# A change to a kernel

A Trainium2 kernel in Tile. Each change is traced through the code before it is run; then its result is given, and at the end why.

## The reference

~~~python
import jax, jax.numpy as jnp
from jax import lax
import numpy as np
D_MODEL = 1024
BATCH = 1
SEQ = 512
DEPTH = 2
GRID_W = 64
CHUNK = 128
Q_BLOCK = 128
N_HEADS = 8
N_KV_HEADS = 2
HEAD_DIM = 64
GQA_GROUP = N_HEADS // N_KV_HEADS
ATTN_WIDTH = N_HEADS * HEAD_DIM
KV_WIDTH = N_KV_HEADS * HEAD_DIM
SG_HEADS = 8
SG_HEAD_DIM = 64
SG_WIDTH = SG_HEADS * SG_HEAD_DIM
MIX_WIDTH = ATTN_WIDTH + SG_WIDTH
IN_WIDTH = ATTN_WIDTH + 2 * KV_WIDTH + 2 * SG_WIDTH
D_FF = 2816
CONV_W = 3
ROPE_THETA = 10000.0
EPS = 1e-6
kernel_name = "hybrid_gmlp_gqa_axialrope_convffn"
def rms_norm(x, g):
    xf = x.astype(jnp.float32)
    y = xf * lax.rsqrt(jnp.mean(xf * xf, axis=-1, keepdims=True) + EPS)
    return (y * g.astype(jnp.float32)).astype(x.dtype)
def axial_rope_tables(seq_len):
    rows = seq_len // GRID_W
    row = jnp.repeat(jnp.arange(rows, dtype=jnp.float32), GRID_W)
    col = jnp.tile(jnp.arange(GRID_W, dtype=jnp.float32), rows)
    axis_dim = HEAD_DIM // 2
    inv_freq = 1.0 / (ROPE_THETA ** (jnp.arange(0, axis_dim, 2, dtype=jnp.float32) / axis_dim))
    ang_r = row[:, None] * inv_freq[None, :]
    ang_c = col[:, None] * inv_freq[None, :]
    return jnp.cos(ang_r), jnp.sin(ang_r), jnp.cos(ang_c), jnp.sin(ang_c)
def rotate(x, cos, sin):
    n = x.shape[-1] // 2
    x1, x2 = x[..., :n], x[..., n:]
    c = cos[None, :, None, :].astype(x.dtype)
    s = sin[None, :, None, :].astype(x.dtype)
    return jnp.concatenate([x1 * c - x2 * s, x2 * c + x1 * s], axis=-1)
def axial_rope(x, tables):
    cr, sr, cc, sc = tables
    half = HEAD_DIM // 2
    return jnp.concatenate([rotate(x[..., :half], cr, sr), rotate(x[..., half:], cc, sc)], axis=-1)
def gqa_attention(q, k, v):
    b, s, _, dh = q.shape
    nblk = s // Q_BLOCK
    qb = q.reshape(b, nblk, Q_BLOCK, N_KV_HEADS, GQA_GROUP, dh)
    qb = jnp.moveaxis(qb, 1, 0)
    scale = HEAD_DIM ** -0.5
    def one_block(qblk):
        sc = jnp.einsum('bqkgd,bskd->bkgqs', qblk, k).astype(jnp.float32) * scale
        p = jax.nn.softmax(sc, axis=-1).astype(v.dtype)
        return jnp.einsum('bkgqs,bskd->bqkgd', p, v)
    o = lax.map(one_block, qb)
    return jnp.moveaxis(o, 0, 1).reshape(b, s, ATTN_WIDTH)
def spatial_gating(u, vv, sg_norm_g, sg_w, sg_b):
    b, s, _ = u.shape
    nc = s // CHUNK
    vv = rms_norm(vv.reshape(b, s, SG_HEADS, SG_HEAD_DIM), sg_norm_g)
    vv = vv.reshape(b, nc, CHUNK, SG_HEADS, SG_HEAD_DIM)
    mixed = jnp.einsum('hpq,bnqhd->bnphd', sg_w, vv) + sg_b.T[:, :, None]
    out = u.reshape(b, nc, CHUNK, SG_HEADS, SG_HEAD_DIM) * mixed
    return out.reshape(b, s, SG_WIDTH)
def depthwise_conv(h, w, bias):
    c = h.shape[-1]
    y = lax.conv_general_dilated(h, w[:, None, :].astype(h.dtype), window_strides=(1,),
                                 padding=[(CONV_W // 2, CONV_W // 2)],
                                 dimension_numbers=('NWC', 'WIO', 'NWC'),
                                 feature_group_count=c)
    return y + bias
def setup_inputs(seed: int = 0) -> dict:
    key = jax.random.key(seed)
    ks = jax.random.split(key, 17)
    f32 = jnp.float32
    nrm = lambda k, shape, scale: jax.random.normal(k, shape, f32) * scale
    gain = lambda k, shape: 1.0 + 0.05 * jax.random.normal(k, shape, f32)
    return {
        "x": jax.random.normal(ks[0], (BATCH, SEQ, D_MODEL), f32),
        "attn_norm_g": gain(ks[1], (DEPTH, D_MODEL)),
        "w_in": nrm(ks[2], (DEPTH, D_MODEL, IN_WIDTH), D_MODEL ** -0.5),
        "q_norm_g": gain(ks[3], (DEPTH, HEAD_DIM)),
        "k_norm_g": gain(ks[4], (DEPTH, HEAD_DIM)),
        "sg_norm_g": gain(ks[5], (DEPTH, SG_HEADS, SG_HEAD_DIM)),
        "sg_w": nrm(ks[6], (DEPTH, SG_HEADS, CHUNK, CHUNK), 0.5 * CHUNK ** -0.5),
        "sg_b": gain(ks[7], (DEPTH, SG_HEADS, CHUNK)),
        "attn_out_g": gain(ks[8], (DEPTH, ATTN_WIDTH)),
        "sg_out_g": gain(ks[9], (DEPTH, SG_WIDTH)),
        "w_o": nrm(ks[10], (DEPTH, MIX_WIDTH, D_MODEL), MIX_WIDTH ** -0.5),
        "ffn_norm_g": gain(ks[11], (DEPTH, D_MODEL)),
        "w_up": nrm(ks[12], (DEPTH, D_MODEL, 2 * D_FF), D_MODEL ** -0.5),
        "conv_w": nrm(ks[13], (DEPTH, CONV_W, 2 * D_FF), CONV_W ** -0.5),
        "conv_b": nrm(ks[14], (DEPTH, 2 * D_FF), 0.02),
        "w_down": nrm(ks[15], (DEPTH, D_FF, D_MODEL), D_FF ** -0.5),
    }
def reference(x, attn_norm_g, w_in, q_norm_g, k_norm_g, sg_norm_g, sg_w, sg_b,
              attn_out_g, sg_out_g, w_o, ffn_norm_g, w_up, conv_w, conv_b, w_down):
    b, s, _ = x.shape
    tables = axial_rope_tables(s)
    split_at = [ATTN_WIDTH, ATTN_WIDTH + KV_WIDTH, ATTN_WIDTH + 2 * KV_WIDTH,
                ATTN_WIDTH + 2 * KV_WIDTH + SG_WIDTH]
    for i in range(DEPTH):
        h = rms_norm(x, attn_norm_g[i])
        proj = h @ w_in[i]
        q, k, v, u, vv = jnp.split(proj, split_at, axis=-1)
        q = rms_norm(q.reshape(b, s, N_HEADS, HEAD_DIM), q_norm_g[i])
        k = rms_norm(k.reshape(b, s, N_KV_HEADS, HEAD_DIM), k_norm_g[i])
        v = v.reshape(b, s, N_KV_HEADS, HEAD_DIM)
        q = axial_rope(q, tables)
        k = axial_rope(k, tables)
        attn_o = gqa_attention(q, k, v)
        sg_o = spatial_gating(jax.nn.gelu(u), jax.nn.gelu(vv),
                              sg_norm_g[i], sg_w[i], sg_b[i])
        merged = jnp.concatenate([rms_norm(attn_o, attn_out_g[i]),
                                  rms_norm(sg_o, sg_out_g[i])], axis=-1)
        x = x + merged @ w_o[i]
        h = rms_norm(x, ffn_norm_g[i]) @ w_up[i]
        h = depthwise_conv(h, conv_w[i], conv_b[i])
        gate, up = jnp.split(h, 2, axis=-1)
        x = x + (jax.nn.silu(gate) * up) @ w_down[i]
    return x
_drawn_inputs = setup_inputs
def setup_inputs(seed=0):
    import zlib
    import numpy as np
    out = dict(_drawn_inputs(seed))
    spreads = {}
    factors = {'sg_norm_g': 3.57, 'conv_b': 3.65}
    for name, (base, spread) in spreads.items():
        noise = np.random.default_rng([zlib.crc32(name.encode()), seed]).standard_normal(out[name].shape)
        drawn = base * np.exp(spread * noise) if base else spread * noise
        out[name] = __import__('jax').numpy.asarray(drawn.astype(out[name].dtype))
    for name, factor in factors.items():
        out[name] = (out[name] * factor).astype(out[name].dtype)
    return out
~~~

## The kernel

This version passes the check below. Parts that the changes do not touch are left out, as marked.

~~~python
from contextlib import ExitStack
import numpy as np
import concourse.bass as bass
import concourse.tile as tile
from concourse import mybir
from concourse.masks import make_identity
from concourse._compat import with_exitstack
F32 = mybir.dt.float32
F32R = mybir.dt.float32r
I32 = mybir.dt.int32
AF = mybir.ActivationFunctionType
ALU = mybir.AluOpType
AX = mybir.AxisListType
P = 128
S = 512
D = 1024
KT = D // P
NT = S // P
DEPTH = 2
HD = 64
NH = 8
NKV = 2
DFF = 2816
NCT = DFF // P
EPS = 1e-6
GROUPS = [8, 8, 4, 2]
GCOLS = [256, 256, 512, 1024]
RAW_BUFS, SPL_BUFS, K8_BUFS, K2_BUFS = 4, 6, 8, 25
AHEAD_LOAD, AHEAD_SPLIT = 6, 3
PROG_AT = """
U00 U01 U02 U03 U10 U12 U13 U20 U11 K U21 Q0 U22 U23 Q1 U30 U31 U32 U33 G0
# ... lines 32 to 39 left out
PK_AN, PK_FN, PK_AO, PK_SO, PK_SB, PK_CW, PK_CB, PK_N = 0, 8, 16, 20, 24, 32, 32 + 3 * 2 * NCT, 32 + 4 * 2 * NCT
IN_W = {"vv": 512, "a1": 512, "u": 512, "a2": 256}
IN_K = {"vv": 2, "a1": 2, "u": 2, "a2": 4}
def ffn_order():
    order = []
    ng = len(GROUPS)
    for g in range(ng):
        lo = sum(GROUPS[:g])
        for j in range(lo, lo + GROUPS[g]):
            order.append(("up", j))
            if g > 0 and j == lo + 1 and g < ng - 1:
                order.append(("dn", g - 1))
    order.append(("dn", ng - 2))
    order.append(("dn", ng - 1))
    return order
def chunk_plan():
    plan = []
    for l in range(DEPTH):
# ... lines 58 to 61 left out
        for nm in ("so", "ao"):
            plan += [((nm, l, c, i), 1024) for c in range(2) for i in range(2)]
        for kind, i in ffn_order():
            if kind == "up":
                plan += [(("up", l, i, h), 1024) for h in range(2)]
            else:
                n, w = GROUPS[i], GCOLS[i]
                plan += [(("dn", l, i, q, h), n * w // 2) for q in range(D // w) for h in range(2)]
    return plan
PLAN = chunk_plan()
CH = 1024
class WStream:
    def __init__(self, nc, wdram, raw_pool, split_pool, ahead_load, ahead_split):
        self.nc, self.w = nc, wdram
        self.raw_pool, self.split_pool = raw_pool, split_pool
        self.al, self.as_ = ahead_load, ahead_split
        self.offs = []
        o = 0
        for _, n in PLAN:
            self.offs.append(o)
            o += n
        self.raw, self.spl = {}, {}
        self.loaded = self.split = self.pos = 0
    def chunk(self, i):
        o, n = self.offs[i] * P, PLAN[i][1]
        return self.w[o:o + n * P].rearrange("(p n) -> p n", p=P)
    def load_to(self, n):
        while self.loaded < min(n, len(PLAN)):
            i = self.loaded
            n_el = PLAN[i][1]
            t = self.raw_pool.tile([P, CH], F32, name="wraw")
            self.nc.sync.dma_start(out=t[:, 0:n_el], in_=self.chunk(i))
            self.raw[i] = t
            self.loaded += 1
    def split_to(self, n):
        nc = self.nc
        while self.split < min(n, len(PLAN)):
            i = self.split
            key, n_el = PLAN[i]
            raw = self.raw.pop(i)
            t = self.split_pool.tile([P, 2, CH], F32R, name="wspl")
            pieces = 2 if i == 0 or pool_lo(key) else 1
            st = n_el // pieces
            for a in range(0, n_el, st):
                e = slice(a, a + st)
                nc.scalar.activation(out=t[:, 0, e], in_=raw[:, e], func=AF.Copy)
                lo = nc.gpsimd if pool_lo(key) else nc.vector
                lo.tensor_tensor(out=t[:, 1, e], in0=raw[:, e], in1=t[:, 0, e].bitcast(F32), op=ALU.subtract)
            self.spl[i] = t
            self.split += 1
    def advance(self):
        self.load_to(self.pos + 1 + self.as_)
        self.split_to(self.pos + 1 + self.as_)
        self.load_to(self.pos + 1 + self.al)
    def next(self, key):
        i = self.pos
        assert PLAN[i][0] == key, (PLAN[i][0], key)
        self.advance()
        self.pos += 1
        return self.spl.pop(i)
def pool_lo(key):
    return key[0] in POOL_LO
ROPE_ENG = (0, 0)
WARM = 8
POOL_LO = ("u", "a2", "so", "ao")
@with_exitstack
def trunk_kernel(ctx: ExitStack, tc: tile.TileContext, xT, wts, pk, gq, rope, out):
    nc = tc.nc
    V, A, G, T = nc.vector, nc.scalar, nc.gpsimd, nc.tensor
    const = ctx.enter_context(tc.tile_pool(name="const", bufs=1))
    xp = ctx.enter_context(tc.tile_pool(name="xp", bufs=1))
    rawp = ctx.enter_context(tc.tile_pool(name="rawp", bufs=RAW_BUFS))
    splp = ctx.enter_context(tc.tile_pool(name="splp", bufs=SPL_BUFS))
    k8p = ctx.enter_context(tc.tile_pool(name="k8p", bufs=K8_BUFS))
    k2p = ctx.enter_context(tc.tile_pool(name="k2p", bufs=K2_BUFS))
    tiny = ctx.enter_context(tc.tile_pool(name="tiny", bufs=1))
    psp = ctx.enter_context(tc.tile_pool(name="psp", bufs=8, space=bass.MemoryType.PSUM))
    def k2(name="k2", dt=F32):
        return k2p.tile([P, 512], dt, tag="k2", name=name)
    def k8(name="k8", dt=F32):
        return k8p.tile([P, 4, 512], dt, tag="k8", name=name)
    def ps(name="ps"):
        return psp.tile([P, 512], F32, tag="ps", name=name)
    def tn(n, name, dt=F32):
        return tiny.tile([P, n], dt, tag=f"tiny_{name}_{n}", name=name)
    ones = const.tile([P, P], F32, name="ones")
    V.memset(ones, 1.0)
    ones_r = const.tile([P, P], F32R, name="ones_r")
    G.tensor_copy(out=ones_r, in_=ones)
    warm = const.tile([P, 1], F32, name="warm")
    V.memset(warm, 0.0)
    A.activation(out=warm, in_=warm, func=AF.Gelu_apprx_tanh)
    x_sb = [xp.tile([P, 512], F32, name=f"x{d}") for d in range(KT)]
    ws = WStream(nc, wts, rawp, splp, ahead_load=AHEAD_LOAD, ahead_split=AHEAD_SPLIT)
    pk0 = const.tile([P, KT], F32, name="pk0")
    nc.scalar.dma_start(out=pk0, in_=pk[:, 0, PK_AN:PK_AN + KT])
    n0 = PLAN[0][1]
    raw0 = rawp.tile([P, CH], F32, name="wraw")
# ... lines 160 to 162 left out
    ws.raw[0] = raw0
    ws.loaded = 1
# ... lines 165 to 168 left out
    ident = const.tile([P, P], F32, name="ident")
# ... lines 170 to 173 left out
    pk_sb = const.tile([P, DEPTH, PK_N], F32, name="pk_sb")
    nc.sync.dma_start(out=pk_sb, in_=pk)
    def rsqrt(v, y, n, name):
        t = tn(n, name + "t", I32)
        a = tn(n, name + "a")
        V.tensor_scalar(out=t, in0=v.bitcast(I32), scalar1=1, scalar2=None, op0=ALU.logical_shift_right)
        V.tensor_scalar(out=y.bitcast(I32), in0=t, scalar1=-1, scalar2=0x5F3759DF, op0=ALU.mult, op1=ALU.add)
        for _ in range(3):
            V.tensor_tensor(out=a, in0=y, in1=y, op=ALU.mult)
            V.scalar_tensor_tensor(out=a, in0=a, scalar=-0.5, in1=v, op0=ALU.mult, op1=ALU.mult)
            V.scalar_tensor_tensor(out=y, in0=a, scalar=1.5, in1=y, op0=ALU.add, op1=ALU.mult)
    def sq_accumulate(acc, src, first):
        if first:
            A.activation(out=acc, in_=src, func=AF.Square)
# ... lines 188 to 191 left out
    def row_rsqrt(acc, width, name):
        bank = ps()
        for b in range(NT):
            T.matmul(bank[:, b:b + 1], lhsT=acc[:, b * P:(b + 1) * P], rhs=ones[:, 0:1], start=(b == 0), stop=(b == NT - 1))
        v = tn(NT, name + "v")
        V.tensor_scalar(out=v, in0=bank[:, 0:NT], scalar1=1.0 / width, scalar2=EPS, op0=ALU.mult, op1=ALU.add)
        r = tn(NT, name + "r")
        rsqrt(v, r, NT, name)
        return r
    def row_broadcast(r):
        rh, rl = tn(NT, "rh", F32R), tn(NT, "rl")
        V.tensor_copy(out=rh, in_=r)
        V.tensor_tensor(out=rl, in0=r, in1=rh.bitcast(F32), op=ALU.subtract)
        bank = ps()
        for i, part in enumerate((rh.bitcast(F32), rl)):
            diag = k2("diag", F32R).rearrange("p (b j) -> p b j", b=NT)
            V.tensor_tensor(out=diag, in0=ident.unsqueeze(1).to_broadcast([P, NT, P]),
                            in1=part.unsqueeze(2).to_broadcast([P, NT, P]), op=ALU.mult)
            T.matmul(bank, lhsT=ones_r, rhs=diag, start=(i == 0), stop=(i == 1))
        rb = k2("rb")
        A.activation(out=rb, in_=bank, func=AF.Copy)
        return rb
    def split_x(d, gcol):
        hi, lo = k2("xh", F32R), k2("xl", F32R)
        A.activation(out=hi, in_=x_sb[d], func=AF.Copy, scale=gcol)
        V.scalar_tensor_tensor(out=lo, in0=x_sb[d], scalar=gcol, in1=hi.bitcast(F32), op0=ALU.mult, op1=ALU.subtract)
        return hi, lo
    def mm3(out, lh, ll, rh, rl, start, stop):
        T.matmul(out, lhsT=lh, rhs=rh, start=start, stop=False)
        T.matmul(out, lhsT=lh, rhs=rl, start=False, stop=False)
        T.matmul(out, lhsT=ll, rhs=rh, start=False, stop=stop)
    xs = [None] * KT
    sqacc = None
    for l in range(DEPTH):
        def col(o):
            return pk_sb[:, l, o:o + 1]
        if l == 0:
# ... lines 229 to 238 left out
        gq_sb = const.tile([P, P], F32, name="gq_sb")
        tc.keep_in_program_order(nc.sync.dma_start(out=gq_sb, in_=gq[l, 0:P].partition_broadcast(P)))
        sgn_bc = k2("sgn")
# ... lines 242 to 244 left out
        tab = const.tile([P, 4, NT, HD], F32, name="tab")
        for i, (g0, c) in enumerate(((0, 1.0), (64, -0.125))):
# ... lines 247 to 250 left out
            for hf in range(2):
                for sw in range(2):
                    o, s_ = hf * 32 + sw * 16, hf * 32 + (1 - sw) * 16
                    G.tensor_tensor(out=tab[:, 2 * i + 1, :, o:o + 16], in0=rope_sb[:, 1, :, o:o + 16],
                                    in1=gsl[:, s_:s_ + 16].unsqueeze(1).to_broadcast([P, NT, 16]), op=ALU.mult)
        def in_group(nm, korder, hooks=None):
            width = IN_W[nm]
            banks = [ps(f"{nm}_{b}") for b in range(NT)]
            for c in range(4):
                w = ws.next((nm, l, c))
                wv = w[:, :, 0:2 * width].rearrange("p t (k n) -> p t k n", k=2)
                if korder:
                    seq = [(k, b) for k in range(2) for b in range(NT)]
                else:
                    seq = [(k, b) for b in range(NT) for k in range(2)]
                if korder and c == 0:
                    hi, lo = xs[0]
                    for lt, rt, first in ((hi, 0, True), (lo, 0, False), (hi, 1, False)):
                        for b in range(NT):
                            T.matmul(banks[b][:, 0:width], lhsT=lt[:, b * P:(b + 1) * P], rhs=wv[:, rt, 0], start=first, stop=False)
                    seq = seq[NT:]
                for k, b in seq:
                    kt = c * 2 + k
                    hi, lo = xs[kt]
                    sl = slice(b * P, (b + 1) * P)
                    mm3(banks[b][:, 0:width], hi[:, sl], lo[:, sl], wv[:, 0, k], wv[:, 1, k], kt == 0, kt == KT - 1)
                if hooks and c in hooks:
                    hooks[c]()
            return banks
        def qk_stat(ssq, bank, b, nh):
            sq = k2("sq")
            A.activation(out=sq[:, 0:nh * HD], in_=bank[:, 0:nh * HD], func=AF.Square)
            V.reduce_sum(out=ssq[:, b * nh:(b + 1) * nh], in_=sq[:, 0:nh * HD].rearrange("p (h d) -> p h d", h=nh), axis=AX.X)
        def qk_norm(ssq, banks, nh, name):
            s3 = ssq.rearrange("p (b h) -> p b h", b=NT)
            V.tensor_tensor(out=s3, in0=s3, in1=r2.unsqueeze(2).to_broadcast([P, NT, nh]), op=ALU.mult)
# ... lines 287 to 297 left out
        def rope_pair(eng, qn, h0, ti):
            src = qn[:, :, h0 * HD:(h0 + 2) * HD].rearrange("p b (h d) -> p b h d", h=2)
            rot, tmp = k2("rot"), k2("rtmp")
            r4 = rot.rearrange("p (b h d) -> p b h d", b=NT, h=2)
            t4 = tmp.rearrange("p (b h d) -> p b h d", b=NT, h=2)
            eng.tensor_tensor(out=r4, in0=src, in1=tab[:, 2 * ti].unsqueeze(2).to_broadcast([P, NT, 2, HD]), op=ALU.mult)
            for hf in range(2):
                for sw in range(2):
                    o, s_ = hf * 32 + sw * 16, hf * 32 + (1 - sw) * 16
                    eng.tensor_tensor(out=t4[:, :, :, o:o + 16], in0=src[:, :, :, s_:s_ + 16],
                                      in1=tab[:, 2 * ti + 1, :, o:o + 16].unsqueeze(2).to_broadcast([P, NT, 2, 16]), op=ALU.mult)
            eng.tensor_tensor(out=rot, in0=rot, in1=tmp, op=ALU.add)
            return rot
        def transpose4(rot):
            bank = ps("tr")
            for b in range(NT):
                T.transpose(bank[:, b * P:(b + 1) * P], rot[:, b * P:(b + 1) * P], ident)
            return bank
        lohalf, hihalf = slice(0, 64), slice(64, 128)
        qt = [None, None]
        qs = [None] * NH
        def q_stacks(pi, bank):
            for par in range(2):
                h = 2 * pi + par
                if h % 4 == 0:
                    qt[h // 4] = k8("qs", F32R)
                a, o = (lohalf, hihalf) if par == 0 else (hihalf, lohalf)
                st = qt[h // 4][:, h % 4]
                A.activation(out=st[a], in_=bank[a], func=AF.Copy)
                V.tensor_tensor(out=st[o], in0=bank[a], in1=st[a].bitcast(F32), op=ALU.subtract)
                qs[h] = st
        def k_stacks(bank):
            kt_ = k8("kk", F32R)
            res = []
            for par in range(2):
                a, o = (lohalf, hihalf) if par == 0 else (hihalf, lohalf)
                kh, kl = kt_[:, 2 * par], kt_[:, 2 * par + 1]
                for d_ in (a, o):
                    A.activation(out=kh[d_], in_=bank[a], func=AF.Copy)
                    V.tensor_tensor(out=kl[d_], in0=bank[a], in1=kh[a].bitcast(F32), op=ALU.subtract)
                res.append((kh, kl))
            return res
        vvx, kk, rots = {}, [], {}
        def vv_stat():
            vvg = vvx["g"]
            ss = tn(NT * NH, "ssv")
            for b in range(NT):
                sq = k2("sq")
                A.activation(out=sq, in_=vvg[:, b], func=AF.Square)
                V.reduce_sum(out=ss[:, b * NH:(b + 1) * NH], in_=sq.rearrange("p (h d) -> p h d", h=NH), axis=AX.X)
            V.tensor_scalar(out=ss, in0=ss, scalar1=1.0 / HD, scalar2=EPS, op0=ALU.mult, op1=ALU.add)
            vvx["r"] = tn(NT * NH, "rsv")
            rsqrt(ss, vvx["r"], NT * NH, "sv")
            vvx["h"], vvx["l"] = k8("vh", F32R), k8("vl", F32R)
        def vv_norm(b):
            vvg, rs, vh, vl = vvx["g"], vvx["r"], vvx["h"], vvx["l"]
            V.tensor_tensor(out=vvg[:, b].rearrange("p (h d) -> p h d", h=NH), in0=vvg[:, b].rearrange("p (h d) -> p h d", h=NH),
                            in1=rs[:, b * NH:(b + 1) * NH].unsqueeze(2).to_broadcast([P, NH, HD]), op=ALU.mult)
            G.tensor_tensor(out=vvg[:, b], in0=vvg[:, b], in1=sgn_bc, op=ALU.mult)
            A.activation(out=vh[:, b], in_=vvg[:, b], func=AF.Copy)
            V.tensor_tensor(out=vl[:, b], in0=vvg[:, b], in1=vh[:, b].bitcast(F32), op=ALU.subtract)
        ab = in_group("a1", True)
        r = row_rsqrt(sqacc, D, "rx")
        r2 = tn(NT, "r2")
        V.tensor_tensor(out=r2, in0=r, in1=r, op=ALU.mult)
# ... lines 363 to 366 left out
        vs = const.tile([P, NKV, NT, P], F32R, name="vs")
# ... lines 368 to 373 left out
        rots[0] = rope_pair(G, qn1, 2, 0)
        rots[1] = rope_pair(V, qn1, 4, 0)
        vb = in_group("vv", False)
        vvx["g"] = k8("vvg")
        for b in range(NT):
            A.activation(out=vvx["g"][:, b], in_=vb[b], func=AF.Gelu_apprx_tanh, scale=r[:, b:b + 1])
        vv_stat()
        for b in range(NT):
            vv_norm(b)
# ... lines 383 to 388 left out
            cb.append(ps("a2"))
# ... lines 390 to 394 left out
        def a2_chain():
            rots["qn"] = qk_norm(ssq2, cb, 4, "qb")
        def a2_rope(i):
            rots[2 + i] = rope_pair(V if ROPE_ENG[i] else G, rots["qn"], 2 * i, 0)
        def scores(h, b):
            kh, kl = kk[h // 4]
            if b == 0:
                pts[h] = ({}, tiny.tile([P, NT], F32, tag="m4", name="m4", bufs=3), tiny.tile([P, NT], F32, tag="sm", name="sm", bufs=3))
# ... lines 403 to 411 left out
            G.tensor_scalar(out=p, in0=p, scalar1=sm[:, b:b + 1], scalar2=1.0, op0=ALU.mult, op1=ALU.mult)
            pt[b] = p
        ats = []
        att = [None]
        asq = [None]
        pair = []
        pts, pT = {}, {}
        def tr_p(h, s):
            if s == 0:
                pT[h] = (k8("ph", F32R), k8("pl", F32R))
            ph, pl = pT[h]
            pt = pts[h][0]
            bank = ps("pT")
            for b in range(NT):
                T.transpose(bank[:, b * P:(b + 1) * P], pt[b][:, s * P:(s + 1) * P], ident)
            A.activation(out=ph[:, s], in_=bank, func=AF.Copy)
            V.tensor_tensor(out=pl[:, s], in0=bank, in1=ph[:, s].bitcast(F32), op=ALU.subtract)
        def pv(h):
            ph, pl = pT.pop(h)
            bank = ps("pv")
            for s in range(NT):
                T.matmul(bank, lhsT=vs[:, h // 4, s], rhs=ph[:, s], start=(s == 0), stop=False)
            for s in range(NT):
                T.matmul(bank, lhsT=vs[:, h // 4, s], rhs=pl[:, s], start=False, stop=(s == NT - 1))
            if h % 2 == 0:
                pair.append(k2("att"))
            at = pair[-1]
            a, o = (lohalf, hihalf) if h % 2 == 0 else (hihalf, lohalf)
            A.activation(out=at[a], in_=bank[o], func=AF.Copy)
            V.tensor_tensor(out=at[a], in0=at[a], in1=bank[a], op=ALU.add)
        def pair_split(pi):
            at = pair[pi]
            if pi % 2 == 0:
                att[0] = k8("ats", F32R)
            hi, lo = att[0][:, 2 * (pi % 2)], att[0][:, 2 * (pi % 2) + 1]
            A.activation(out=hi, in_=at, func=AF.Copy, scale=col(PK_AO + pi))
            V.scalar_tensor_tensor(out=lo, in0=at, scalar=col(PK_AO + pi), in1=hi.bitcast(F32), op0=ALU.mult, op1=ALU.subtract)
            ats.append((hi, lo))
        def pair_square(pi):
            at = pair[pi]
            if pi == 0:
# ... lines 453 to 493 left out
        wo = {}
        def out_mm(kind, dt, src):
            c = dt // 4
            if (kind, c) not in wo:
# ... lines 498 to 533 left out
            V.tensor_tensor(out=tm, in0=bank, in1=sgx["rb"], op=ALU.mult)
# ... lines 535 to 553 left out
        xs = newxs
        rb, rf, held = [None], [None], [None]
        gt = {}
        gpair = [None]
        def up(j):
            banks = [ps("upg"), ps("upv")]
            wv = [ws.next(("up", l, j, hf)).rearrange("p t (k n) -> p t k n", k=4) for hf in range(2)]
            seq = [(k, i) for k in range(KT) for i in range(2)] if j == 0 else [(k, i) for i in range(2) for k in range(KT)]
            for n, (k, i) in enumerate(seq):
                cs = slice(i * P, (i + 1) * P)
                mm3(banks[i], wv[k // 4][:, 0, k % 4, cs], wv[k // 4][:, 1, k % 4, cs], xs[k][0], xs[k][1], k == 0, k == KT - 1)
                if j == 1 and n == KT - 1:
                    rb[0] = row_broadcast(rf[0])
                    up_post(0, held[0])
            if j == 0:
                rf[0] = row_rsqrt(sqacc, D, "rf")
                held[0] = banks
            else:
                up_post(j, banks)
        def up_post(j, banks):
            t = []
            ht = k8("ht")
            for i in range(2):
                ct = i * NCT + j
                h = ht[:, i]
                V.tensor_tensor(out=h, in0=banks[i], in1=rb[0], op=ALU.mult)
                tt = ht[:, 2 + i]
                A.activation(out=tt, in_=h, func=AF.Identity, scale=col(PK_CW + 2 * NCT + ct), bias=col(PK_CB + ct))
                V.scalar_tensor_tensor(out=tt[:, 1:S], in0=h[:, 0:S - 1], scalar=col(PK_CW + ct), in1=tt[:, 1:S],
                                       op0=ALU.mult, op1=ALU.add)
                V.scalar_tensor_tensor(out=tt[:, 0:S - 1], in0=h[:, 1:S], scalar=col(PK_CW + 4 * NCT + ct), in1=tt[:, 0:S - 1],
                                       op0=ALU.mult, op1=ALU.add)
                t.append(tt)
            A.activation(out=t[0], in_=t[0], func=AF.Silu)
            V.tensor_tensor(out=t[0], in0=t[0], in1=t[1], op=ALU.mult)
            if j % 2 == 0:
                gpair[0] = k8("g", F32R)
            hi, lo = gpair[0][:, 2 * (j % 2)], gpair[0][:, 2 * (j % 2) + 1]
            A.activation(out=hi, in_=t[0], func=AF.Copy)
            V.tensor_tensor(out=lo, in0=t[0], in1=hi.bitcast(F32), op=ALU.subtract)
            gt[j] = (hi, lo)
        def down(g):
            nonlocal sqacc, xs
            n, w = GROUPS[g], GCOLS[g]
# ... lines 598 to 605 left out
                    bank = ps("dn")
# ... lines 607 to 626 left out
            if last and l < DEPTH - 1:
                xs = nxt
        for kind, i in ffn_order():
            if kind == "up":
                up(i)
            else:
                down(i)
def host_arrays(x, attn_norm_g, w_in, q_norm_g, k_norm_g, sg_norm_g, sg_w, sg_b,
                attn_out_g, sg_out_g, w_o, ffn_norm_g, w_up, conv_w, conv_b, w_down):
    f32 = np.float32
# ... lines 637 to 640 left out
    xT = np.ascontiguousarray(x[0].T.reshape(KT, P, S).transpose(1, 0, 2))
    def blk(w):
        k, n = w.shape
        return w.reshape(k // P, P, n).transpose(1, 0, 2).reshape(P, -1)
# ... lines 645 to 652 left out
    parts = []
    for key, n_el in PLAN:
        kind, l = key[0], key[1]
        if kind in IN_W:
# ... lines 657 to 659 left out
        elif kind in ("so", "ao"):
            r0 = (512 if kind == "so" else 0) + key[3] * 256
            a = blk(w_o[l][r0:r0 + 256, key[2] * 512:(key[2] + 1) * 512])
        elif kind == "up":
            j, hf = key[2], key[3]
            rows = w_up[l][hf * 512:(hf + 1) * 512]
            a = blk(np.concatenate([rows[:, j * P:(j + 1) * P], rows[:, DFF + j * P:DFF + (j + 1) * P]], axis=1))
        else:
            g, q, hf = key[2], key[3], key[4]
            n, w = GROUPS[g], GCOLS[g]
            r0 = (sum(GROUPS[:g]) + hf * (n // 2)) * P
            a = blk(w_down[l][r0:r0 + n // 2 * P, q * w:(q + 1) * w])
        assert a.shape == (P, n_el)
        parts.append(a.reshape(-1))
    wts = np.concatenate(parts)
    def cols_of(v):
        return v.reshape(-1, P).T
# ... lines 677 to 688 left out
_INS = ["xT", "wts", "pk", "gq", "rope"]
def build(arrays):
    import concourse.bacc as _bacc
    nc = _bacc.Bacc("TRN2", target_bir_lowering=False, num_devices=1)
    args = [nc.dram_tensor(f"in_{n}", arrays[n].shape, mybir.dt.from_np(arrays[n].dtype), kind="ExternalInput").ap()
            for n in _INS]
    args.append(nc.dram_tensor("out_y", (P, KT, S), F32, kind="ExternalOutput").ap())
    with tile.TileContext(nc) as tc:
        trunk_kernel(tc, *args)
    return nc
# ... lines 699 to 706 left out
~~~

## The check

Each version is built for the chip and then run in the instruction-level simulator with its race detector on. The run must end, and the outputs must be finite and agree with the reference within bounds. A version can fail by a data race, a semaphore race, a deadlock, NaN or inf, wrong values, a read of memory that it has not written, or a refusal by the build. The simulator fills memory that was never written with NaN and refuses most reads of bytes that still belong to an earlier tile. Tile gives a tile its slot at its first write; tiles of one tag take their slots in the order in which the code first writes them, while other ready work may be reordered; a deadlock over slots is found when the kernel is built.

## Change 1, to the kernel above

~~~diff
--- before.py
+++ after.py
@@ -23,9 +23,10 @@
 DFF = 2816
 NCT = DFF // P
 EPS = 1e-6
-GROUPS = [8, 8, 4, 2]
-GCOLS = [256, 256, 512, 1024]
-RAW_BUFS, SPL_BUFS, K8_BUFS, K2_BUFS = 4, 6, 8, 25
+GROUPS = [4, 4, 4, 4, 4, 2]
+GCOLS = [512, 512, 512, 512, 512, 1024]
+J0 = 2
+RAW_BUFS, SPL_BUFS, CMB_BUFS, K8_BUFS, K2_BUFS = 4, 6, 2, 3, 45
 AHEAD_LOAD, AHEAD_SPLIT = 6, 3
 PROG_AT = """
 U00 U01 U02 U03 U10 U12 U13 U20 U11 K U21 Q0 U22 U23 Q1 U30 U31 U32 U33 G0
@@ -41,14 +42,20 @@
 IN_W = {"vv": 512, "a1": 512, "u": 512, "a2": 256}
 IN_K = {"vv": 2, "a1": 2, "u": 2, "a2": 4}
 def ffn_order():
-    order = []
+    order = [("c", j) for j in range(J0)]
     ng = len(GROUPS)
-    for g in range(ng):
-        lo = sum(GROUPS[:g])
-        for j in range(lo, lo + GROUPS[g]):
-            order.append(("up", j))
-            if g > 0 and j == lo + 1 and g < ng - 1:
-                order.append(("dn", g - 1))
+    ends = {sum(GROUPS[:g + 1]) - 1: g for g in range(ng)}
+    order += [("A", J0), ("B", J0)]
+    for j in range(J0, NCT):
+        order.append(("C", j))
+        if j + 1 < NCT:
+            order.append(("A", j + 1))
+        order.append(("D", j))
+        if j + 1 < NCT:
+            order.append(("B", j + 1))
+        g = ends.get(j - 1)
+        if g is not None and g < ng - 2:
+            order.append(("dn", g))
     order.append(("dn", ng - 2))
     order.append(("dn", ng - 1))
     return order
@@ -62,18 +69,21 @@
         for nm in ("so", "ao"):
             plan += [((nm, l, c, i), 1024) for c in range(2) for i in range(2)]
         for kind, i in ffn_order():
-            if kind == "up":
+            if kind == "c":
                 plan += [(("up", l, i, h), 1024) for h in range(2)]
-            else:
+            elif kind in "ABC":
+                plan.append((("up" + kind, l, i), 2048 if kind == "A" else 0))
+            elif kind == "dn":
                 n, w = GROUPS[i], GCOLS[i]
                 plan += [(("dn", l, i, q, h), n * w // 2) for q in range(D // w) for h in range(2)]
     return plan
 PLAN = chunk_plan()
 CH = 1024
 class WStream:
-    def __init__(self, nc, wdram, raw_pool, split_pool, ahead_load, ahead_split):
+    def __init__(self, nc, wdram, raw_pool, split_pool, cmb_pool, k2, ahead_load, ahead_split):
         self.nc, self.w = nc, wdram
-        self.raw_pool, self.split_pool = raw_pool, split_pool
+        self.raw_pool, self.split_pool, self.cmb_pool, self.k2 = raw_pool, split_pool, cmb_pool, k2
+        self.pair = {}
         self.al, self.as_ = ahead_load, ahead_split
         self.offs = []
         o = 0
@@ -82,32 +92,67 @@
             o += n
         self.raw, self.spl = {}, {}
         self.loaded = self.split = self.pos = 0
-    def chunk(self, i):
-        o, n = self.offs[i] * P, PLAN[i][1]
+    def chunk(self, i, a=0, n=None):
+        o, n = (self.offs[i] + a) * P, n or PLAN[i][1]
         return self.w[o:o + n * P].rearrange("(p n) -> p n", p=P)
     def load_to(self, n):
         while self.loaded < min(n, len(PLAN)):
             i = self.loaded
             n_el = PLAN[i][1]
-            t = self.raw_pool.tile([P, CH], F32, name="wraw")
-            self.nc.sync.dma_start(out=t[:, 0:n_el], in_=self.chunk(i))
-            self.raw[i] = t
+            ts = []
+            for a in range(0, n_el, CH):
+                w = min(CH, n_el - a)
+                t = self.raw_pool.tile([P, CH], F32, name="wraw")
+                self.nc.sync.dma_start(out=t[:, 0:w], in_=self.chunk(i, a, w))
+                ts.append(t)
+            self.raw[i] = ts[0] if len(ts) == 1 else ts
             self.loaded += 1
+    def halves(self, src, e, key, out=None, dma=None):
+        nc = self.nc
+        if out is None:
+            t = self.split_pool.tile([P, 2, CH], F32R, name="wspl")
+            hi, lo = t[:, 0, e], t[:, 1, e]
+        else:
+            t = out
+            hi, lo = out
+        nc.scalar.activation(out=hi, in_=src, func=AF.Copy)
+        if key[0] in DMA_LO if dma is None else dma:
+            nc.scalar.activation(out=lo, in_=src, func=AF.Copy, scale=-1.0)
+            nc.gpsimd.dma_start(out=lo.bitcast(F32), in_=src, accum_op=ALU.add)
+        else:
+            nc.vector.tensor_tensor(out=lo, in0=src, in1=hi.bitcast(F32), op=ALU.subtract)
+        return t
     def split_to(self, n):
-        nc = self.nc
+        V = self.nc.vector
         while self.split < min(n, len(PLAN)):
             i = self.split
             key, n_el = PLAN[i]
-            raw = self.raw.pop(i)
-            t = self.split_pool.tile([P, 2, CH], F32R, name="wspl")
-            pieces = 2 if i == 0 or pool_lo(key) else 1
-            st = n_el // pieces
-            for a in range(0, n_el, st):
-                e = slice(a, a + st)
-                nc.scalar.activation(out=t[:, 0, e], in_=raw[:, e], func=AF.Copy)
-                lo = nc.gpsimd if pool_lo(key) else nc.vector
-                lo.tensor_tensor(out=t[:, 1, e], in0=raw[:, e], in1=t[:, 0, e].bitcast(F32), op=ALU.subtract)
-            self.spl[i] = t
+            if key[0] == "upA":
+                r0, r1 = self.raw.pop(i)
+                lo, hi = slice(0, 512), slice(512, 1024)
+                c = self.cmb_pool.tile([P, CH], F32, name="wcmb")
+                V.tensor_tensor(out=c[:, lo], in0=r0[:, lo], in1=r0[:, hi], op=ALU.subtract)
+                V.tensor_tensor(out=c[:, hi], in0=r0[:, hi], in1=r1[:, hi], op=ALU.add)
+                V.tensor_tensor(out=r0[:, hi], in0=c[:, hi], in1=r0[:, lo], op=ALU.subtract)
+                self.pair[key[1:]] = (r0, r1, c)
+                self.spl[i] = self.halves(r0, slice(0, CH), key)
+            elif key[0] == "upB":
+                self.spl[i] = self.halves(self.pair[key[1:]][2], slice(0, CH), key)
+            elif key[0] == "upC":
+                r0, r1, _ = self.pair.pop(key[1:])
+                s4 = self.k2("s4")
+                V.tensor_tensor(out=s4, in0=r1[:, 0:512], in1=r0[:, 512:1024], op=ALU.subtract)
+                four = self.halves(s4, None, key, out=(self.k2("s4h", F32R), self.k2("s4l", F32R)), dma=False)
+                self.spl[i] = (self.halves(r1, slice(0, CH), key), four)
+            else:
+                raw = self.raw.pop(i)
+                pieces = 2 if i == 0 else 1
+                st = n_el // pieces
+                t = self.split_pool.tile([P, 2, CH], F32R, name="wspl")
+                for a in range(0, n_el, st):
+                    e = slice(a, a + st)
+                    self.halves(raw[:, e], e, key, out=(t[:, 0, e], t[:, 1, e]))
+                self.spl[i] = t
             self.split += 1
     def advance(self):
         self.load_to(self.pos + 1 + self.as_)
@@ -119,11 +164,10 @@
         self.advance()
         self.pos += 1
         return self.spl.pop(i)
-def pool_lo(key):
-    return key[0] in POOL_LO
 ROPE_ENG = (0, 0)
 WARM = 8
-POOL_LO = ("u", "a2", "so", "ao")
+POOL_LO = ()
+DMA_LO = ("vv", "u", "a2", "ws", "so", "ao", "up", "dn", "upB", "upC")
 @with_exitstack
 def trunk_kernel(ctx: ExitStack, tc: tile.TileContext, xT, wts, pk, gq, rope, out):
     nc = tc.nc
@@ -132,6 +176,7 @@
     xp = ctx.enter_context(tc.tile_pool(name="xp", bufs=1))
     rawp = ctx.enter_context(tc.tile_pool(name="rawp", bufs=RAW_BUFS))
     splp = ctx.enter_context(tc.tile_pool(name="splp", bufs=SPL_BUFS))
+    cmbp = ctx.enter_context(tc.tile_pool(name="cmbp", bufs=CMB_BUFS))
     k8p = ctx.enter_context(tc.tile_pool(name="k8p", bufs=K8_BUFS))
     k2p = ctx.enter_context(tc.tile_pool(name="k2p", bufs=K2_BUFS))
     tiny = ctx.enter_context(tc.tile_pool(name="tiny", bufs=1))
@@ -152,7 +197,7 @@
     V.memset(warm, 0.0)
     A.activation(out=warm, in_=warm, func=AF.Gelu_apprx_tanh)
     x_sb = [xp.tile([P, 512], F32, name=f"x{d}") for d in range(KT)]
-    ws = WStream(nc, wts, rawp, splp, ahead_load=AHEAD_LOAD, ahead_split=AHEAD_SPLIT)
+    ws = WStream(nc, wts, rawp, splp, cmbp, k2, ahead_load=AHEAD_LOAD, ahead_split=AHEAD_SPLIT)
     pk0 = const.tile([P, KT], F32, name="pk0")
     nc.scalar.dma_start(out=pk0, in_=pk[:, 0, PK_AN:PK_AN + KT])
     n0 = PLAN[0][1]
@@ -314,24 +359,20 @@
                 T.transpose(bank[:, b * P:(b + 1) * P], rot[:, b * P:(b + 1) * P], ident)
             return bank
         lohalf, hihalf = slice(0, 64), slice(64, 128)
-        qt = [None, None]
         qs = [None] * NH
         def q_stacks(pi, bank):
             for par in range(2):
                 h = 2 * pi + par
-                if h % 4 == 0:
-                    qt[h // 4] = k8("qs", F32R)
                 a, o = (lohalf, hihalf) if par == 0 else (hihalf, lohalf)
-                st = qt[h // 4][:, h % 4]
+                st = k2("qs", F32R)
                 A.activation(out=st[a], in_=bank[a], func=AF.Copy)
                 V.tensor_tensor(out=st[o], in0=bank[a], in1=st[a].bitcast(F32), op=ALU.subtract)
                 qs[h] = st
         def k_stacks(bank):
-            kt_ = k8("kk", F32R)
             res = []
             for par in range(2):
                 a, o = (lohalf, hihalf) if par == 0 else (hihalf, lohalf)
-                kh, kl = kt_[:, 2 * par], kt_[:, 2 * par + 1]
+                kh, kl = k2("kk", F32R), k2("kk", F32R)
                 for d_ in (a, o):
                     A.activation(out=kh[d_], in_=bank[a], func=AF.Copy)
                     V.tensor_tensor(out=kl[d_], in0=bank[a], in1=kh[a].bitcast(F32), op=ALU.subtract)
@@ -343,7 +384,7 @@
             ss = tn(NT * NH, "ssv")
             for b in range(NT):
                 sq = k2("sq")
-                A.activation(out=sq, in_=vvg[:, b], func=AF.Square)
+                A.activation(out=sq, in_=vvg[b], func=AF.Square)
                 V.reduce_sum(out=ss[:, b * NH:(b + 1) * NH], in_=sq.rearrange("p (h d) -> p h d", h=NH), axis=AX.X)
             V.tensor_scalar(out=ss, in0=ss, scalar1=1.0 / HD, scalar2=EPS, op0=ALU.mult, op1=ALU.add)
             vvx["r"] = tn(NT * NH, "rsv")
@@ -351,11 +392,11 @@
             vvx["h"], vvx["l"] = k8("vh", F32R), k8("vl", F32R)
         def vv_norm(b):
             vvg, rs, vh, vl = vvx["g"], vvx["r"], vvx["h"], vvx["l"]
-            V.tensor_tensor(out=vvg[:, b].rearrange("p (h d) -> p h d", h=NH), in0=vvg[:, b].rearrange("p (h d) -> p h d", h=NH),
+            V.tensor_tensor(out=vvg[b].rearrange("p (h d) -> p h d", h=NH), in0=vvg[b].rearrange("p (h d) -> p h d", h=NH),
                             in1=rs[:, b * NH:(b + 1) * NH].unsqueeze(2).to_broadcast([P, NH, HD]), op=ALU.mult)
-            G.tensor_tensor(out=vvg[:, b], in0=vvg[:, b], in1=sgn_bc, op=ALU.mult)
-            A.activation(out=vh[:, b], in_=vvg[:, b], func=AF.Copy)
-            V.tensor_tensor(out=vl[:, b], in0=vvg[:, b], in1=vh[:, b].bitcast(F32), op=ALU.subtract)
+            G.tensor_tensor(out=vvg[b], in0=vvg[b], in1=sgn_bc, op=ALU.mult)
+            A.activation(out=vh[:, b], in_=vvg[b], func=AF.Copy)
+            V.tensor_tensor(out=vl[:, b], in0=vvg[b], in1=vh[:, b].bitcast(F32), op=ALU.subtract)
         ab = in_group("a1", True)
         r = row_rsqrt(sqacc, D, "rx")
         r2 = tn(NT, "r2")
@@ -374,9 +415,9 @@
         rots[0] = rope_pair(G, qn1, 2, 0)
         rots[1] = rope_pair(V, qn1, 4, 0)
         vb = in_group("vv", False)
-        vvx["g"] = k8("vvg")
+        vvx["g"] = [k2("vvg") for _ in range(NT)]
         for b in range(NT):
-            A.activation(out=vvx["g"][:, b], in_=vb[b], func=AF.Gelu_apprx_tanh, scale=r[:, b:b + 1])
+            A.activation(out=vvx["g"][b], in_=vb[b], func=AF.Gelu_apprx_tanh, scale=r[:, b:b + 1])
         vv_stat()
         for b in range(NT):
             vv_norm(b)
@@ -412,27 +453,28 @@
             G.tensor_scalar(out=p, in0=p, scalar1=sm[:, b:b + 1], scalar2=1.0, op0=ALU.mult, op1=ALU.mult)
             pt[b] = p
         ats = []
-        att = [None]
         asq = [None]
         pair = []
         pts, pT = {}, {}
         def tr_p(h, s):
             if s == 0:
-                pT[h] = (k8("ph", F32R), k8("pl", F32R))
+                pT[h] = ({}, {})
             ph, pl = pT[h]
             pt = pts[h][0]
             bank = ps("pT")
             for b in range(NT):
                 T.transpose(bank[:, b * P:(b + 1) * P], pt[b][:, s * P:(s + 1) * P], ident)
-            A.activation(out=ph[:, s], in_=bank, func=AF.Copy)
-            V.tensor_tensor(out=pl[:, s], in0=bank, in1=ph[:, s].bitcast(F32), op=ALU.subtract)
+            ph[s] = k2("ph", F32R)
+            pl[s] = k2("pl", F32R)
+            A.activation(out=ph[s], in_=bank, func=AF.Copy)
+            V.tensor_tensor(out=pl[s], in0=bank, in1=ph[s].bitcast(F32), op=ALU.subtract)
         def pv(h):
             ph, pl = pT.pop(h)
             bank = ps("pv")
             for s in range(NT):
-                T.matmul(bank, lhsT=vs[:, h // 4, s], rhs=ph[:, s], start=(s == 0), stop=False)
+                T.matmul(bank, lhsT=vs[:, h // 4, s], rhs=ph[s], start=(s == 0), stop=False)
             for s in range(NT):
-                T.matmul(bank, lhsT=vs[:, h // 4, s], rhs=pl[:, s], start=False, stop=(s == NT - 1))
+                T.matmul(bank, lhsT=vs[:, h // 4, s], rhs=pl[s], start=False, stop=(s == NT - 1))
             if h % 2 == 0:
                 pair.append(k2("att"))
             at = pair[-1]
@@ -441,9 +483,7 @@
             V.tensor_tensor(out=at[a], in0=at[a], in1=bank[a], op=ALU.add)
         def pair_split(pi):
             at = pair[pi]
-            if pi % 2 == 0:
-                att[0] = k8("ats", F32R)
-            hi, lo = att[0][:, 2 * (pi % 2)], att[0][:, 2 * (pi % 2) + 1]
+            hi, lo = k2("ats", F32R), k2("ats", F32R)
             A.activation(out=hi, in_=at, func=AF.Copy, scale=col(PK_AO + pi))
             V.scalar_tensor_tensor(out=lo, in0=at, scalar=col(PK_AO + pi), in1=hi.bitcast(F32), op0=ALU.mult, op1=ALU.subtract)
             ats.append((hi, lo))
@@ -554,30 +594,107 @@
         xs = newxs
         rb, rf, held = [None], [None], [None]
         gt = {}
-        gpair = [None]
-        def up(j):
+        def up_plain(j):
             banks = [ps("upg"), ps("upv")]
-            wv = [ws.next(("up", l, j, hf)).rearrange("p t (k n) -> p t k n", k=4) for hf in range(2)]
+            wv = [ws.next(("up", l, j, hf)).rearrange("p t (i k n) -> p t i k n", i=2, k=4) for hf in range(2)]
             seq = [(k, i) for k in range(KT) for i in range(2)] if j == 0 else [(k, i) for i in range(2) for k in range(KT)]
             for n, (k, i) in enumerate(seq):
-                cs = slice(i * P, (i + 1) * P)
-                mm3(banks[i], wv[k // 4][:, 0, k % 4, cs], wv[k // 4][:, 1, k % 4, cs], xs[k][0], xs[k][1], k == 0, k == KT - 1)
+                w = wv[k % 2]
+                mm3(banks[i], w[:, 0, 1 - i, k // 2], w[:, 1, 1 - i, k // 2], xs[k][0], xs[k][1], k == 0, k == KT - 1)
                 if j == 1 and n == KT - 1:
                     rb[0] = row_broadcast(rf[0])
-                    up_post(0, held[0])
+                    up_post(0, scaled(held[0]))
+                    for kp in range(KT // 2):
+                        side(kp)
             if j == 0:
                 rf[0] = row_rsqrt(sqacc, D, "rf")
                 held[0] = banks
             else:
-                up_post(j, banks)
-        def up_post(j, banks):
+                up_post(j, scaled(banks))
+        def scaled(banks):
+            hs = []
+            for bank in banks:
+                hs.append(k2("h"))
+                V.tensor_tensor(out=hs[-1], in0=bank, in1=rb[0], op=ALU.mult)
+            return hs
+        lo2, hi2 = slice(0, 256), slice(256, 512)
+        zunits = []
+        def unit(name):
+            n = len(zunits)
+            if n < 4 * K8_BUFS:
+                if n % 4 == 0:
+                    zk8.append(k8("z", F32R))
+                u = zk8[-1][:, n % 4]
+            else:
+                u = k2(name, F32R)
+            zunits.append(u)
+            return u
+        zk8, Z = [], []
+        def side(kp):
+            e, o = k2("zx"), k2("zx")
+            for t, d in ((e, 2 * kp), (o, 2 * kp + 1)):
+                V.scalar_tensor_tensor(out=t, in0=x_sb[d], scalar=col(PK_FN + d), in1=rb[0], op0=ALU.mult, op1=ALU.mult)
+            ta, tb = k2("zt"), k2("zt")
+            V.tensor_tensor(out=ta[:, lo2], in0=e[:, lo2], in1=e[:, hi2], op=ALU.subtract)
+            G.tensor_tensor(out=ta[:, hi2], in0=o[:, lo2], in1=e[:, lo2], op=ALU.subtract)
+            V.tensor_tensor(out=tb[:, lo2], in0=o[:, lo2], in1=ta[:, lo2], op=ALU.subtract)
+            G.tensor_tensor(out=tb[:, hi2], in0=o[:, hi2], in1=tb[:, lo2], op=ALU.subtract)
+            u = unit("ze")
+            parts = [(e[:, hi2], u[:, lo2], u[:, hi2])] + [(t, unit("zh"), unit("zl")) for t in (o, ta, tb)]
+            for t, h, w in parts:
+                A.activation(out=h, in_=t, func=AF.Copy)
+                V.tensor_tensor(out=w, in0=t, in1=h.bitcast(F32), op=ALU.subtract)
+            (b1, o_, a_, t_) = [(h, w) for _, h, w in parts]
+            cut = lambda p, s_: (p[0][:, s_], p[1][:, s_])
+            Z.append({"B11": b1, "B22": cut(o_, lo2), "B21": cut(o_, hi2), "T1": cut(a_, lo2), "T3": cut(a_, hi2),
+                      "T2": cut(t_, lo2), "T4": cut(t_, hi2)})
+        pairs = {}
+        def product(out, hi, lo, z, first, last):
+            for kp in range(KT // 2):
+                sl = slice(kp * P, (kp + 1) * P)
+                rh, rl = Z[kp][z]
+                for n, (w, r) in enumerate(((hi, rh), (hi, rl), (lo, rh))):
+                    T.matmul(out, lhsT=w[:, sl], rhs=r, start=first and kp == 0 and n == 0,
+                             stop=last and kp == KT // 2 - 1 and n == 2, skip_group_check=True)
+        def stage(kind, j):
+            if kind in "AB":
+                w = ws.next(("up" + kind, l, j))
+                bank = ps("u" + kind)
+                p0, p1 = ("B11", "T2") if kind == "A" else ("T3", "T1")
+                product(bank[:, lo2], w[:, 0, 0:512], w[:, 1, 0:512], p0, True, False)
+                product(bank[:, hi2], w[:, 0, 512:1024], w[:, 1, 512:1024], p1, False, True)
+                c = k2("pc")
+                A.activation(out=c, in_=bank, func=AF.Copy)
+                pairs.setdefault(j, {})[kind] = (bank, c)
+                if kind == "B":
+                    x, y = pairs[j]["A"][1], c
+                    u = k2("pu")
+                    gate = k2("h")
+                    V.tensor_tensor(out=u[:, lo2], in0=x[:, lo2], in1=x[:, hi2], op=ALU.add)
+                    V.tensor_tensor(out=u[:, hi2], in0=y[:, lo2], in1=y[:, hi2], op=ALU.add)
+                    V.tensor_tensor(out=gate[:, lo2], in0=u[:, lo2], in1=u[:, hi2], op=ALU.add)
+                    pairs[j].update(u=u, gate=gate)
+            elif kind == "C":
+                w, four = ws.next(("upC", l, j))
+                pairs[j]["w"] = (w, four)
+                bank = pairs[j]["A"][0]
+                product(bank[:, lo2], w[:, 0, 0:512], w[:, 1, 0:512], "B21", False, True)
+                val = pairs[j]["val"] = k2("h")
+                A.activation(out=val[:, hi2], in_=bank[:, lo2], func=AF.Copy)
+            else:
+                p = pairs.pop(j)
+                (w, four), bank, u = p["w"], p["B"][0], p["u"]
+                product(bank[:, lo2], w[:, 0, 512:1024], w[:, 1, 512:1024], "T4", False, False)
+                product(bank[:, hi2], four[0], four[1], "B22", False, True)
+                V.tensor_tensor(out=p["gate"][:, hi2], in0=bank[:, lo2], in1=u[:, lo2], op=ALU.add)
+                V.tensor_tensor(out=p["val"][:, lo2], in0=bank[:, hi2], in1=u[:, lo2], op=ALU.add)
+                up_post(j, [p["gate"], p["val"]])
+        def up_post(j, hs):
             t = []
-            ht = k8("ht")
             for i in range(2):
                 ct = i * NCT + j
-                h = ht[:, i]
-                V.tensor_tensor(out=h, in0=banks[i], in1=rb[0], op=ALU.mult)
-                tt = ht[:, 2 + i]
+                h = hs[i]
+                tt = k2("ht")
                 A.activation(out=tt, in_=h, func=AF.Identity, scale=col(PK_CW + 2 * NCT + ct), bias=col(PK_CB + ct))
                 V.scalar_tensor_tensor(out=tt[:, 1:S], in0=h[:, 0:S - 1], scalar=col(PK_CW + ct), in1=tt[:, 1:S],
                                        op0=ALU.mult, op1=ALU.add)
@@ -586,9 +703,7 @@
                 t.append(tt)
             A.activation(out=t[0], in_=t[0], func=AF.Silu)
             V.tensor_tensor(out=t[0], in0=t[0], in1=t[1], op=ALU.mult)
-            if j % 2 == 0:
-                gpair[0] = k8("g", F32R)
-            hi, lo = gpair[0][:, 2 * (j % 2)], gpair[0][:, 2 * (j % 2) + 1]
+            hi, lo = k2("g", F32R), k2("g", F32R)
             A.activation(out=hi, in_=t[0], func=AF.Copy)
             V.tensor_tensor(out=lo, in0=t[0], in1=hi.bitcast(F32), op=ALU.subtract)
             gt[j] = (hi, lo)
@@ -627,10 +742,12 @@
             if last and l < DEPTH - 1:
                 xs = nxt
         for kind, i in ffn_order():
-            if kind == "up":
-                up(i)
+            if kind == "c":
+                up_plain(i)
+            elif kind == "dn":
+                down(i)
             else:
-                down(i)
+                stage(kind, i)
 def host_arrays(x, attn_norm_g, w_in, q_norm_g, k_norm_g, sg_norm_g, sg_w, sg_b,
                 attn_out_g, sg_out_g, w_o, ffn_norm_g, w_up, conv_w, conv_b, w_down):
     f32 = np.float32
@@ -660,10 +777,14 @@
         elif kind in ("so", "ao"):
             r0 = (512 if kind == "so" else 0) + key[3] * 256
             a = blk(w_o[l][r0:r0 + 256, key[2] * 512:(key[2] + 1) * 512])
-        elif kind == "up":
-            j, hf = key[2], key[3]
-            rows = w_up[l][hf * 512:(hf + 1) * 512]
-            a = blk(np.concatenate([rows[:, j * P:(j + 1) * P], rows[:, DFF + j * P:DFF + (j + 1) * P]], axis=1))
+        elif kind in ("up", "upA"):
+            j = key[2]
+            w = w_up[l].reshape(KT // 2, 2, P, 2 * DFF)
+            c = [slice(DFF + j * P, DFF + (j + 1) * P), slice(j * P, (j + 1) * P)]
+            a = np.concatenate([blk(w[:, hf, :, s_].reshape(-1, P)) for hf in ((key[3],) if kind == "up" else (0, 1)) for s_ in c],
+                               axis=1)
+        elif kind in ("upB", "upC"):
+            continue
         else:
             g, q, hf = key[2], key[3], key[4]
             n, w = GROUPS[g], GCOLS[g]
@@ -689,7 +810,7 @@
 _INS = ["xT", "wts", "pk", "gq", "rope"]
 def build(arrays):
     import concourse.bacc as _bacc
-    nc = _bacc.Bacc("TRN2", target_bir_lowering=False, num_devices=1)
+    nc = _bacc.Bacc("TRN2", target_bir_lowering=False, num_devices=1, dynamic_dma_scratch_size=8192)
     args = [nc.dram_tensor(f"in_{n}", arrays[n].shape, mybir.dt.from_np(arrays[n].dtype), kind="ExternalInput").ap()
             for n in _INS]
     args.append(nc.dram_tensor("out_y", (P, KT, S), F32, kind="ExternalOutput").ap())
~~~

### Trace

**1. The hunks in order.**
- Constants: `GROUPS` becomes six groups. The pools become raw 4, spl 6, cmb 2, k8 3 and k2 45.
- `ffn_order` and `chunk_plan`: two plain `c` columns, then stages A, B, C, D per j. Keys are `upA` (2048 elements), `upB` (0) and `upC` (0).
- `WStream`: chunk offset `a`, a list of raw tiles, `halves` with a DMA accumulate, combinations in `wcmb`, and s4 tiles in `k2`.
- Engine choice: `POOL_LO` is emptied and `DMA_LO` is added.
- Attention: `qs`, `kk`, `vvg`, `ph`, `pl` and `ats` move from k8 to k2.
- FFN: `up_plain`, `scaled`, `side`, `product`, `stage` and a new `up_post`.
- Host: new layout for `up` and `upA`. `upB` and `upC` are skipped.
- Build: DMA scratch of 8192.

**2. Space.** Does SBUF still hold it?
- Before, per partition: raw 4×4 KiB = 16, spl 6×8 = 48, k8 8×8 = 64, k2 25×2 = 50, x 16. The sum is 194 KiB.
- After: raw 16, spl 48, cmb 2×4 = 8, k8 3×8 = 24, k2 45×2 = 90, x 16. The sum is 202 KiB.
- In bytes, 198656 becomes 206848, a growth of 8192. The Trainium skill's SBUF page gives 224 KiB active less a 16 KiB descriptor scratch. The scratch argument of 8192 gives 8192 bytes back, if it counts bytes per partition as the 16 KiB does.
- Const and tiny tiles keep 14 KiB in both versions. The sum closes evenly.

**3. The DMA low half.** `halves` writes hi = round(src), then lo = round(-src) = -hi. Then `nc.gpsimd.dma_start(out=lo.bitcast(F32), in_=src, accum_op=ALU.add)` leaves src - hi.
- The DMA page allows accumulation only from GpSimd, and the queue is GpSimd. Both sides are F32 by the bitcast, so nothing is cast.
- The page warns about another access to the bytes while an accumulate is in flight. The only other write is the ScalarE copy, and it overlaps the same tile, so Tile's tracking orders it. The matmul read is ordered after the DMA in the same way.

**4. Raw slots.** Could the sync queue block for ever?
- `upA` takes two of four slots, and both are read until `upC` is split (`self.pair.pop`).
- Around j = 4 the plan reads C4, A5, B5, four dn chunks of 4*512//2 = 1024, C5. A5 holds two slots while the dn chunks cycle through the other two. Each is freed by its own split, which needs nothing from A6.
- A6's load waits for C5's split, which needs only r0 and r1 of A5. No cycle appears.
- `upB` and `upC` run the load loop zero times and store an empty list that is never popped. That is harmless.

**5. Split and cmb slots.** At `next(A j+1)` the lookahead of three reaches A(j+2). Live wspl tiles are C j, A j+1, B j+1, C j+1 and A j+2, which is 5 of 6. Tile c of j dies at the B split, so two cmb slots suffice.

**6. k2 and k8 in the FFN.** `side` makes 7 units per kp, 28 in total. The first 12 fill three k8 tiles and 16 go to k2.
- During `up_plain(1)`, if `newxs` holds 16 k2 tiles, the live count is 16 + 16 Z + rb 1 + s4h/s4l 2 + g of column 0 2 + four temporaries = 41 of 45.
- In mid-run at D(4) it is Z 16, g 8 plus 2 new, s4 halves 4, the pc tile of A(5), u, gate, val and two ht, about 36.
- The attention phase cannot be counted, because `mix`, `scores` and `sg_*` are partly left out.

**7. PSUM flags.** Stage A starts lo2 with `first=True`, which clears the whole bank's bits. The hi2 half starts without the flag, finds clear bits and overwrites, as the PSUM page states for disjoint columns. C and D add without the flag onto set bits. The earlier ScalarE and VectorE reads of the bank do not change the bits. The order holds.

**8. The algebra.** Take Ve, Ge, Vo, Go as value and gate columns with even and odd k tiles. Then r0 should be [Ve|Ge] and r1 should be [Vo|Go].
- The combinations are c = [Ve-Ge | Ge+Go], r0 hi = Ge+Go-Ve (S2), and s4 = Vo-S2.
- On x, with B11 = e[hi2], B12 = e[lo2], B21 = o[hi2] and B22 = o[lo2], ta = [T1|T3] and tb = [T2 | B21-T2].
- Bank A is [P1|P6] and bank B is [P7|P5]. `gate[lo2]` = P1+P6+P7+P5 is the lo2 gate. `val[hi2]` = P1+P2. `gate[hi2]` = P7 + Go·(B21-T2) + P1+P6. `val[lo2]` = P5 + S4·B22 + P1+P6.
- All four match the seven-product scheme, provided r0 and r1 hold those blocks.

**9. Do r0 and r1 hold those blocks?** The host builds, for `upA`, `blk` of four pieces of 512 columns joined on axis 1, so a is (128, 2048) and passes `assert a.shape == (P, n_el)`. It then runs the unchanged `parts.append(a.reshape(-1))`. Element (p, c) therefore sits at p*2048 + c after the chunk's base.
- The device loads with `self.chunk(i, a, w)`, w = 1024: `o, n = (self.offs[i] + a) * P, n or PLAN[i][1]`, then `self.w[o:o + n * P].rearrange("(p n) -> p n", p=P)`.
- For a = 0, partition p reads flat p*1024 to p*1024+1023:
  - Partition 0 gets host row 0, columns 0-1023, which is right.
  - Partition 1 gets flat 1024-2047, which is host row 0, columns 1024-2047. That is Vo and Go of row 0, not Ve and Ge of row 1.
  - Partition 2 gets row 1.
  - Partition 127 gets row 63, columns 1024-2047.
- For a = 1024 the base moves by 131072 = 64*2048, so r1 starts at host row 64. Partition 0 of r1 should be row 0, columns 1024-2047.

The device expects two blocks of (128, 1024) one after the other, while the host writes one with a row length of 2048.

**10. Could another line repair the order?** The printed lines run from the `upA` branch through the assert and append to `wts = np.concatenate(parts)` without a gap. The omitted part of that loop is the body of the `IN_W` branch and the `ws` branch. All reads stay inside the chunk's 262144 elements, so nothing goes out of bounds and every byte is finite. Plain `up` chunks have row length 1024 and agree: `wv[k % 2]` with `1 - i` and `k // 2` picks the right piece.

**11. Effect.** For j = 2 to 21 in both layers, weights of one contraction row are multiplied by the x features of another. Twenty of the 22 FFN column pairs then give unrelated values of normal size. These go through conv, SiLU and `w_down` into x.

**12. Weighing.** The layout disagreement is certain on every schedule and raises no error by itself. The open risks are a slot cycle in the attention phase and a builder objection to an F32R operand last written through an F32 view. Both rest on unseen lines or rules. The forecast is finite output that is far from the reference.

Verdict before the run: it gives wrong values (chance of passing: 4 in 100).

### Result

The version gave wrong values.

~~~text
output 0 (1, 512, 1024): relative error 6.823e-01 (under 2e-2 is asked for); farthest at (0, 406, 190): 2.3588106632232666 for -3.8690695762634277
~~~

## Trying a fix

Step 9 found it: `parts.append(a.reshape(-1))` stores each `upA` array in rows of 2048, while `load_to` reads two blocks in rows of 1024. Misplaced weights in 20 of 22 column pairs give the relative error 6.823e-01 against 2e-2. The host must store blocks of `CH` columns.

~~~diff
--- before.py
+++ after.py
@@ -792,5 +792,5 @@
             a = blk(w_down[l][r0:r0 + n // 2 * P, q * w:(q + 1) * w])
         assert a.shape == (P, n_el)
-        parts.append(a.reshape(-1))
+        parts += [a[:, c0:c0 + CH].reshape(-1) for c0 in range(0, n_el, CH)]
     wts = np.concatenate(parts)
     def cols_of(v):
~~~

Each `upA` chunk becomes two blocks of 131072 elements at the offsets that `chunk(i, 0, 1024)` and `chunk(i, 1024, 1024)` read. Chunks of at most 1024 elements keep their bytes, and the total length stays. The device program is unchanged and already ran to its end without a race. What remains is a second numerical fault hidden by the first, in the combinations or in left-out lines; the seven products check out, so a pass is likely. Chance of passing: 94 in 100.

The patched version passed the check.

The passing run confirms that the block order was the fault and that nothing hidden behind it breaks the check; the patched version was not run on a chip. The patch cures the fault: the host now stores what the device loads. It adds no order and gives up no part of the change. The products, the DMA accumulate and the slot counts passed together, and no run tested one of them alone.

## Why change 1 failed

The rule comes from the code: writer and reader of `wts` must agree on the pitch inside a chunk, and `"(p n) -> p n"` takes its pitch from the length of the piece asked for. Before the change each chunk had at most `CH` elements per partition and was loaded as one block, so the two pitches were equal. A chip would compute the same wrong values, since the addresses are fixed by the code.

The trace in hindsight. The forecast was right, by the right cause. Step 9 decided it. Step 6 is false in "s4 halves 4" at D(4): `next` for A(5) splits only up to the second dn chunk, so C(5) is not yet split and 2 halves are live, making the sum about 34. Step 4 is off in "A6's load waits for C5's split": while A5 holds two raw slots, the dn chunks use the other two, and those come free at the splits of the last two dn chunks, which stand before C5 in the plan; its conclusion that no cycle appears stands. Step 7 is off in "VectorE reads of the bank": before the products of C and D only ScalarE reads the bank, VectorE reads the SBUF copies `x` and `y`; its conclusion stands. The first run already reached a comparison, so the build's space, the slot cycles and the F32R operand written through an F32 view stopped neither build nor run; the patched version keeps those lines and passed. The attention slot count rested on left-out lines, as steps 6 and 12 said.

To carry over. When a packed weight chunk grows beyond one load tile, compute the flat address of partition 1 and of the second piece on both the host and the device side, because the shape assert and the total size agree even when the pitch does not.
